# A change to a kernel

A Trainium2 kernel in raw Bass. Each change is traced through the code before it is run; then its result is given, and at the end why.

## The inputs

From the reference program:

~~~python
D_MODEL = 1024
BATCH = 1
SEQ = 256
DEPTH = 2
DEC_BATCH = 8
DEC_SEQ = 1
PAST_LEN = 256
PAGE_SIZE = 128
N_A_LAYERS = DEPTH // 2
N_B_LAYERS = DEPTH - N_A_LAYERS
N_DENSE = (DEPTH + 1) // 2
N_MOE = DEPTH // 2
GLA_HEADS = 4
GLA_KEY_DIM = D_MODEL // 2
GLA_VAL_DIM = D_MODEL
GLA_DK = GLA_KEY_DIM // GLA_HEADS
GLA_DV = GLA_VAL_DIM // GLA_HEADS
GLA_GATE_RANK = 16
GLA_GATE_NORM = 16.0
GLA_CHUNK = 64
GLA_IN_DIM = 2 * GLA_KEY_DIM + 2 * GLA_VAL_DIM + GLA_GATE_RANK
SB_HEADS = 16
SB_HEAD_DIM = D_MODEL // SB_HEADS
SB_QBLOCK = 128
SB_BIAS_INIT = -7.0
D_FF = 2816
N_EXPERTS = 8
TOP_K = 2
D_FF_EXPERT = 3584
EPS = 1e-6
kernel_name = "yoco_gla_stickbreaking_adaln_decoder_step"
~~~

The reference program's inputs, by name, type and shape:

~~~text
x_prompt: float32 [1, 256, 1024]
x_sample: float32 [8, 1, 1024]
cache_k: float32 [20, 128, 16, 64]
cache_v: float32 [20, 128, 16, 64]
state_gla: float32 [1, 8, 4, 128, 256]
page_table: int32 [8, 2]
c_prompt: float32 [1, 1024]
c_sample: float32 [8, 1024]
ada_w: float32 [2, 1024, 6144]
ada_b: float32 [2, 6144]
norm_mix: float32 [2, 1024]
norm_ffn: float32 [2, 1024]
gla_w_in: float32 [1, 1024, 3088]
gla_w_gate2: float32 [1, 16, 512]
gla_b_gate: float32 [1, 512]
gla_norm: float32 [1, 256]
gla_w_out: float32 [1, 1024, 1024]
kv_norm: float32 [1024]
kv_ada_w: float32 [1024, 2048]
kv_ada_b: float32 [2048]
kv_w: float32 [1024, 2048]
sb_w_q: float32 [1, 1024, 1024]
sb_b: float32 [1, 16]
sb_w_out: float32 [1, 1024, 1024]
ffn_w_gate_up: float32 [1, 1024, 5632]
ffn_w_down: float32 [1, 2816, 1024]
moe_w_router: float32 [1, 1024, 8]
moe_b_router: float32 [1, 8]
moe_w_gate_up: float32 [1, 8, 1024, 7168]
moe_w_down: float32 [1, 8, 3584, 1024]
final_norm: float32 [1024]
final_ada_w: float32 [1024, 2048]
final_ada_b: float32 [2048]
~~~

## The kernel

This version passes the check below. Parts that the changes do not touch are left out, as marked.

~~~python
from contextlib import ExitStack
import concourse.bass as bass
from concourse import mybir
ALU = mybir.AluOpType
ACT = mybir.ActivationFunctionType
AX = mybir.AxisListType
F32 = mybir.dt.float32
F32R = mybir.dt.float32r
U32 = mybir.dt.uint32
I32 = mybir.dt.int32
P = 128
D = 1024
KC = D // P
TP = 256
NB = 8
T = TP + NB
TT = 3
TOK = [P, P, NB]
NC9 = 1 + NB
STRIP = 32
STRIPS = P // STRIP
GH, DK, DV, C = 4, 128, 256, 64
# ... lines 23 to 25 left out
SH, SD = 16, 64
PAGES = 2
FF, FE, NE = 2816, 3584, 8
FFC, FEC = FF // P, FE // P
DOWN_ROWS = -(-FFC // KC)
# ... lines 31 to 34 left out
RING = 3
UNITS = 4
QUART = 1024
# ... lines 38 to 46 stand in the diff
IN_OF = {MIX0: IN_GLA, FFN0: IN_FFN, MIX1: IN_Q, KV: IN_KV}
SHORT, SHORT_IN = list(IN_OF), list(IN_OF.values())
LONG_NO = {MIX0: 0, FFN1: 1, FINAL: 2}
ROOT_NO = {MIX0: 0, FFN0: 1, MIX1: 2, FFN1: 3, FINAL: 4}
SHIFT = {MIX0: 0, FFN0: 24, KV: 96, MIX1: 48, FFN1: 72, FINAL: 112}
SCALE = {MIX0: 8, FFN0: 32, KV: 104, MIX1: 56, FFN1: 80, FINAL: 120}
GAIN = {MIX0: 0, FFN0: 16, KV: 32, MIX1: 8, FFN1: 24, FINAL: 40}
GATE = {MIX0: 16, FFN0: 40, MIX1: 64, FFN1: 88}
# ... lines 55 to 61 left out
ADA_BANKS = [[banks for start, banks in ADA_GROUPS if start <= i][-1][i % 2] for i in range(len(ADA_ORDER))]
# ... lines 63 to 73 left out
SLOT_AT, BEFORE = [], []
for tile in STREAM:
    SLOT_AT.append(SLOT_AT[TILE_AT[STAYS[tile]]] if tile in STAYS else (SLOT_AT[-1] + 1) % RING if SLOT_AT else 0)
    BEFORE.append(max((n for n, s in enumerate(SLOT_AT[:-1]) if s == SLOT_AT[-1]), default=None))
# ... lines 78 to 91 stand in the diff
UNIT_AT = {t: 4 * n for n, t in enumerate(SPLIT)}
# ... lines 93 to 108 left out
def build(nc, A, O, cap=0):
    y_prompt, y_sample, k_prompt, v_prompt, gla_prompt, k_sample, v_sample, gla_sample = O
    ctx = ExitStack()
    with ctx:
        def sb(name, shape, dt=F32):
            return ctx.enter_context(nc.sbuf_tensor(name, shape, dt))
        def sem(name):
            return ctx.enter_context(nc.semaphore(name))
# ... lines 117 to 119 left out
        stage = ExitStack()
# ... lines 121 to 123 left out
        stage = ExitStack()
        e_ring = [stage.enter_context(nc.sbuf_tensor(f"e_ring{i}", [P, TILE], F32)) for i in range(2)]
# ... lines 126 to 139 left out
        ident = sb("ident", [P, P])
        ones = sb("ones", [P, P])
        neg_after = sb("neg_after", [P, P])
        before = sb("before", [P, P])
# ... lines 144 to 152 left out
        psum = ctx.enter_context(nc.psum_tensor("psum", [P, 8 * 512], F32))
        pb = [psum[:, i * 512:(i + 1) * 512] for i in range(8)]
        stages = ctx.enter_context(ExitStack())
        def st_sb(stage, name, shape, dt=F32):
            return stage.enter_context(nc.sbuf_tensor(name, shape, dt))
        hh = st_sb(stages, "hh", [P, KC, T], F32R)
        hl = st_sb(stages, "hl", [P, KC, T], F32R)
        stage = ExitStack()
# ... lines 161 to 163 left out
        def piece(at, shape, work=work):
# ... lines 165 to 173 left out
        crow, at = piece(0, [NC9, D])
        csilu, at = piece(at, [NC9, D])
        at = 0
        la, at = piece(at, [P, GH, T])
# ... lines 178 to 182 left out
        cum, at = piece(at, [P, 32, HALF])
        qd, at = piece(at, [P, 32, HALF])
        kd, at = piece(at, [P, 32, HALF])
        qo, at = piece(at, [P, 16, HALF])
        ko, at = piece(at, [P, 16, HALF])
        qe, at = piece(at, [P, GH, TP])
        dec, at = piece(at, [P, 16])
# ... lines 190 to 192 left out
        rT, at = piece(at, [GR, T])
        ktok, at = piece(at, [P, 2, GH * DK])
        st, at = piece(at, [P, 8, C])
# ... lines 196 to 199 left out
        k_rows, at = piece(at, [P, NB, DK])
        restart, _ = piece(at, [P, TP])
        rows_kv, at = piece(at, [P, 3 * P])
        ss_o, at = piece(at, [P, 2 * GH + 1])
# ... lines 204 to 211 left out
        stage = ExitStack()
# ... lines 213 to 217 left out
        stage = ExitStack()
        kvq = st_sb(stage, "kvq", [P, 24, T])
        work3 = st_sb(stage, "work3", [P, WORK3])
        kvtok, at = piece(0, [P, TT, 2 * D], work3)
        q_row, at = piece(at, [P, D], work3)
        q_rows = [h[:].rearrange("p k t -> p (k t)")[:, i * D:(i + 1) * D] for i in range(2)] + [q_row]
        p_buf, at = piece(at, [P, 2, 2, 384], work3)
        l_buf, at = piece(at, [P, 2, 2, 384], work3)
        zs, at = piece(at, [P, PAGES, NB, STRIP], work3)
        ls, at = piece(at, [P, PAGES, NB, SH], work3)
        own_v, at = piece(at, [P, 8, SD], work3)
        qs_tok, at = piece(at, [NB, D], work3)
        own, at = piece(at, [P, 8], work3)
        sel_own, at = piece(at, [P, STRIPS], work3)
# ... lines 232 to 244 left out
        stage = ExitStack()
# ... lines 246 to 267 left out
        e_ring += [st_sb(stage, "e_ring2", [P, TILE])] + [ring[slot] for slot in OLD_SLOTS]
        gathered = ExitStack()
        x_tok = st_sb(gathered, "x_tok", [P, 2, D])
# ... lines 271 to 280 stand in the diff
        square_sum = st_sb(gathered, "square_sum", [P, 2])
        squares_s = st_sb(gathered, "squares_s", [P, NB])
        gathered.close()
        last_kept = y_g[0:KC, 0:3 * P]
        back = [ring[0][:, t * 2 * D:(t + 1) * 2 * D].rearrange("p (c d) -> p c d", c=2) for t in range(2)]
# ... lines 286 to 292 stand in the diff
        stage.close()
        def sel(b):
            return ident[0:NB, b:b + 1].to_broadcast([NB, P])
        S = {}
# ... lines 297 to 318 left out
              "tile_used", "xe_turned", "xe_act_kept", "xe_dve_kept", "gate_up_kept", "e_silu", "turned",
# ... lines 320 to 343 left out
        lands, count = [], [0] * RING
# ... lines 345 to 347 left out
        e_loaded = new_loaded + [loaded[slot] for slot in OLD_SLOTS]
        E_LAND0 = [16 * 2, 16 * TT, 1] + [count[slot] for slot in OLD_SLOTS]
# ... lines 350 to 357 left out
        def quarter(raw, kind, j, ks=4):
# ... lines 359 to 363 left out
        def unit(v, kind, n, ks=4):
# ... lines 365 to 382 left out
        def landed(eng, kind, i):
# ... lines 384 to 394 stand in the diff
        def rows(w, lo, n, c0=0, c1=D):
            return w[lo:lo + n * P, c0:c1].rearrange("(k p) c -> p k c", p=P)
        @block.sync
        def _(eng):
# ... lines 399 to 401 left out
            for n, (kind, i) in enumerate(STREAM):
                dst, landing = ring[SLOT_AT[n]], loaded[SLOT_AT[n]]
# ... lines 404 to 409 left out
                if kind in ("k_cache", "v_cache"):
                    cache = A["cache_k" if kind == "k_cache" else "cache_v"].rearrange("n s h d -> n s (h d)")
                    for j in range(4):
                        b, page = 2 * i + j // 2, j % 2
                        eng.dma_start(dst[:, j * D:(j + 1) * D], cache[pages[b, page]]).then_inc(landing, 16)
                    continue
                c = i * 512
                if kind == "ada":
# ... lines 418 to 420 left out
                    eng.dma_start(cols8(dst), rows(w, 0, KC, c, c + 512)).then_inc(landing, 16)
# ... lines 422 to 426 left out
                elif kind == "ffn_down":
                    half, r = i // DOWN_ROWS, i % DOWN_ROWS
                    k = chunks_of(kind, i)
                    eng.dma_start(cols8(dst)[:, 0:k, :], rows(A["ffn_w_down"][0], r * D, k, half * 512,
                                                              half * 512 + 512)).then_inc(landing, 16)
                else:
                    w = {"gla_in": A["gla_w_in"][0], "gla_out": A["gla_w_out"][0], "kv": A["kv_w"],
                         "sb_q": A["sb_w_q"][0], "sb_out": A["sb_w_out"][0]}[kind]
# ... lines 435 to 454 stand in the diff
                if j >= E_RING - RING:
# ... lines 456 to 470 stand in the diff
            eng.memset(ones[:], 1.0).then_inc(S["consts"], 1)
            eng.memset(ident[:], 0.0).then_inc(S["consts"], 1)
            eng.memset(neg_ones[:], -1.0).then_inc(S["consts"], 1)
            eng.wait_ge(S["consts"], 3)
            eng.affine_select(out=ident[:], in_=ident[:], compare_op=ALU.not_equal, fill=1.0, base=0,
# ... lines 476 to 512 left out
            src = A["state_gla"][0].rearrange("b h k v -> b k h v")
            dst = gla_sample[0].rearrange("b h k v -> b k h v")
# ... lines 515 to 533 left out
            for g in range(STRIPS):
                lo, at0 = g * STRIP, g % 2 * 2 + g // 2
# ... lines 536 to 568 left out
            def expert_rows(e):
                eng.indirect_dma_start(xe_rows[:], None, h_rows,
# ... lines 571 to 579 stand in the diff
            eng.wait_ge(S["most_ready"], 1)
            busiest = eng.value_load(most[0:1, 0:1], min_val=0, max_val=T)
            with eng.If(busiest <= cap):
# ... lines 583 to 585 left out
                eng.wait_ge(S["rows_placed"], 5)
                eng.wait_ge(S["xe_turned"], 2)
                expert_rows(1)
                eng.nop().then_inc(S["y_kept_free"], 1)
                for e in range(NE):
# ... lines 591 to 593 left out
                    eng.wait_ge(S["y_e_kept"], e + 1)
                    send_outputs(expert_out[e * CAP:(e + 1) * CAP, :], y_e)
                    eng.wait_ge(S["y_g_kept"], e + 1)
                    send_outputs(expert_gated[e * CAP:(e + 1) * CAP, :], y_g)
                    eng.wait_ge(S["y_e_sent"], 64 * (e + 1))
                    if e < NE - 1:
                        eng.nop().then_inc(S["y_kept_free"], 1)
                eng.wait_ge(S["tile_used"], NE * PER_E)
# ... lines 602 to 616 left out
        def _(eng):
# ... lines 618 to 702 left out
            def free_bank(n):
                if n >= 4:
                    who, value = empt[n - 4]
# ... lines 706 to 919 left out
            def later_sums(g):
# ... lines 921 to 925 left out
                for a in range(2):
                    last = eng.matmul(pb[2 * (g % 2) + a][:, 256:384], neg_ones[:], lg[:, a, P:2 * P], start=False, stop=True,
                                      skip_group_check=True)
                last.then_inc(S["rc_done"], 1)
            def values(g):
# ... lines 931 to 933 left out
                to = [pb[4][a * SD:(a + 1) * SD, 0:TP] for a in range(2)]
# ... lines 935 to 1021 left out
            for t in range(TT):
                n = TOK[t]
                to = pb[5][0:n, t * NE:(t + 1) * NE]
# ... lines 1025 to 1037 left out
            eng.wait_ge(S["rows_placed"], 1)
# ... lines 1039 to 1041 left out
            for lo, hi, value in ((1, 4, 3), (4, NE, 4)):
                eng.wait_ge(S["rows_placed"], value)
# ... lines 1044 to 1049 left out
            with eng.If(busiest <= cap):
                eng.wait_ge(S["last_gains"], 1)
                for n, row in enumerate((mod[:, GATE[FFN1]:GATE[FFN1] + KC, 0], gain[:, FINAL, :, 0],
# ... lines 1053 to 1130 stand in the diff
                    t, a = i // 2, i % 2
                    for j in range(4):
                        last = eng.transpose(pb[i][:, j * P:(j + 1) * P], x[:, 4 * a + j, t * P:(t + 1) * P], ident[:])
# ... lines 1134 to 1147 left out
            with eng.Else():
                eng.wait_ge(S["expert_rows"], 16)
                eng.wait_ge(S["down_kept"], 1)
                for t in range(TT):
                    n = TOK[t]
                    last = eng.transpose(pb[4][0:NE, t * P:t * P + n], gate_tok[0:n, t, :], ident[0:n, 0:n])
                last.then_inc(S["gateT_done"], 1)
                eng.wait_ge(S["gateT_kept"], 1)
                for e in range(NE):
# ... lines 1157 to 1194 stand in the diff
                    if i == 0:
# ... lines 1196 to 1203 left out
        def _(eng):
# ... lines 1205 to 1209 left out
            def split(m, late=False):
# ... lines 1211 to 1213 left out
                ks = chunks_of(kind, i)
# ... lines 1215 to 1468 left out
            eng.copy(lg8[:], pb[4][0:NE, 0:T]).then_inc(S["lg_kept"], 1)
            def keep_h_tok(i):
                t, a = i // 2, i % 2
                eng.wait_ge(S["h_tok_turned"], i + 1)
                eng.copy(h_tok[0:TOK[t], t, a * 512:(a + 1) * 512], pb[6 + i % 2][0:TOK[t], :]).then_inc(S["h_tok_kept"], 1)
# ... lines 1474 to 1486 left out
            eng.preload_act_table_set("silu_and_others")
# ... lines 1488 to 1520 stand in the diff
                    eng.copy(x_tok[:, i // 2, i % 2 * 512:(i % 2 + 1) * 512], pb[i]).then_inc(S["once_kept"], 1)
# ... lines 1522 to 1536 left out
                link(eng.copy(y_e[0:NB, :], psum[0:NB, 5 * 512:7 * 512]))
                eng.dma_start(y_sample.rearrange("b s d -> (b s) d"), y_e[0:NB, :]).then_inc(S["y_stored"], 16)
            with eng.Else():
                eng.wait_ge(S["gateT_done"], 1)
                eng.copy(gateT[:], pb[4][0:NE, 0:T]).then_inc(S["gateT_kept"], 1)
# ... lines 1542 to 1551 stand in the diff
                    t, a = i // 2, i % 2
                    eng.wait_ge(S["y_turned"], i + 1)
                    eng.copy(ytok[0:TOK[t], t, a * 512:(a + 1) * 512], pb[4 + i % 2][0:TOK[t], :]).then_inc(S["y_kept"], 1)
        @block.vector
        def _(eng):
# ... lines 1557 to 1561 left out
            def split(m, late=False):
# ... lines 1563 to 1565 left out
                ks = chunks_of(kind, i)
# ... lines 1567 to 1569 left out
                eng.tensor_tensor(unit(w_lo, kind, m, ks), quarter(slot(kind, i), kind, m % 4, ks),
                                  unit(w_hi, kind, m, ks), ALU.subtract).then_inc(S["lo_ready"], 1)
# ... lines 1572 to 1578 left out
            def ada_add(i):
                o = ADA_ORDER[i]
                eng.wait_ge(S["ada_turned"], i + 1)
                to, got = mod[:, 4 * o:4 * o + 4, :], pb[ADA_BANKS[i]].rearrange("p (k g c) -> p k c g", k=4, c=STRIP)
# ... lines 1583 to 1604 left out
            def gain_half(a):
                ks = slice(4 * a, 4 * a + 4)
# ... lines 1607 to 1684 left out
            def add_to_x(got, k, gate, parted, value):
                xs, ts = x[:, k, TP:T], tmp8[:, k, :]
                eng.scalar_tensor_tensor(x[:, k, 0:TP], got[:, 0:TP], mod[:, gate + k, 0:1], x[:, k, 0:TP], ALU.mult, ALU.add)
                eng.tensor_tensor(ts, got[:, TP:T], mod[:, gate + k, 1:NC9], ALU.mult).then_inc(parted, 1)
                eng.wait_ge(parted, value)
                return eng.tensor_tensor(xs, xs, ts, ALU.add)
# ... lines 1691 to 1981 left out
            eng.tensor_copy(row_from[0:CAP, 0:1], pb[4][0:CAP, 0:1]).then_inc(S["rows_placed"], 1)
# ... lines 1983 to 1992 left out
            with eng.If(busiest <= cap):
# ... lines 1994 to 2004 left out
                link(eng.tensor_scalar(slot_sum[:], slot_sum[:], ELSEWHERE, None, ALU.add))
# ... lines 2006 to 2040 stand in the diff
                    link(eng.scalar_tensor_tensor(x_tok[:, t, :], back[t][:, 0, :], w1[:, t:t + 1], x_tok[:, t, :], ALU.mult, ALU.add))
# ... lines 2042 to 2063 left out
            with eng.Else():
                steps[0] = branched
                eng.tensor_tensor(gate_tok[:], hit[:], per_expert(w1[:, 0:TT]), ALU.mult)
# ... lines 2067 to 2093 stand in the diff
         (1, NB, GH, DK, DV)]
def kernel(**inputs):
# ... lines 2096 to 2105 left out
    outs = [nc.dram_tensor(f"out_{i}", s, F32, kind="ExternalOutput").ap() for i, s in enumerate(_OUTS)]
# ... lines 2107 to 2109 left out
~~~

## The check

Each version is built for the chip and then run in the instruction-level simulator with its race detector on. The run must end, and the outputs must be finite and agree with the reference within bounds. A version can fail by a data race, a semaphore race, a deadlock, NaN or inf, wrong values, a read of memory that it has not written, or a refusal by the build. The simulator fills memory that was never written with NaN and refuses most reads of bytes that still belong to an earlier tile.

## Change 1, to the kernel above

~~~diff
--- before.py
+++ after.py
@@ -38,9 +38,8 @@
 AHEAD = UNITS - 1
 CAP = 96
 ROUNDS = 3
-FULL, REST = 256, 128
+OUT = D // (ROUNDS + 1)
 E_RING = 6
-PAIR = 2
 TILE = 4096
 MIX0, FFN0, MIX1, KV, FFN1, FINAL = range(6)
 IN_GLA, IN_GLA_OUT, IN_FFN, IN_Q, IN_KV, IN_SB_OUT = range(6)
@@ -78,14 +77,14 @@
 BASE = SLOT_AT[-1] + 1
 OLD_SLOTS = [(BASE + j) % RING for j in range(RING)]
 LAST_IN = [max(n for n, s in enumerate(SLOT_AT) if s == slot) for slot in OLD_SLOTS]
-PER_E = 21
-PER_BODY = PAIR * PER_E
-UP_TILES = 14
-GROUPS = ((0, 4, FULL), (4, 4, FULL), (8, 4, FULL), (12, 2, REST))
-GROUP_CHUNKS = (8, 8, 8, 4)
-CHUNK0 = (0, 8, 16, 24)
-TURN_AT = {4: 0, 8: 1, 12: 2, 14: 3}
-ROWS_TURN_AT = 18
+HALVES = ((0, 512), (2048, 384))
+HALF_TILES = 4
+UP_TILES = 4 * HALF_TILES
+DOWN_CHUNKS = (4, 4, 4, 4, 3, 3, 3, 3)
+PER_E = UP_TILES + len(DOWN_CHUNKS)
+CHUNKS = ((0, 8), (8, 8), (16, 12))
+TURN_AT = {9: 0, 11: 1, 17: 2}
+ROWS_TURN_AT = 21
 WORK = 13 * 1024 + 96
 WORK3 = WORK - 3 * P - SH
 SPLIT = [t for t in STREAM if t[0] not in ("k_cache", "v_cache", "ada")]
@@ -271,10 +270,12 @@
         row_bc = st_sb(gathered, "row_bc", [P, 3, D])
         xe_rows = st_sb(gathered, "xe_rows", [CAP, D])
         xe = st_sb(gathered, "xe", [P, KC, CAP])
-        picks = st_sb(gathered, "picks", [P, NE * TT, CAP], F32R)
+        routing = ExitStack()
+        picks = st_sb(routing, "picks", [P, NE * TT, CAP], F32R)
+        routing.close()
         at = st_sb(gathered, "at", [P, FEC, CAP])
-        silu_e = st_sb(gathered, "silu_e", [P, ROUNDS * FULL])
-        act_e = st_sb(gathered, "act_e", [P, ROUNDS * FULL])
+        silu_e = st_sb(gathered, "silu_e", [P, ROUNDS * 512])
+        act_e = st_sb(gathered, "act_e", [P, ROUNDS * 512])
         y_e = st_sb(gathered, "y_e", [P, D])
         y_g = st_sb(gathered, "y_g", [P, D])
         gate_s = st_sb(gathered, "gate_s", [NB, 2, NB])
@@ -286,7 +287,6 @@
         back.append(ring[1][:, 0:2 * D].rearrange("p (c d) -> p c d", c=2))
         gate_bc = st_sb(stage, "gate_bc", [P, NE, T])
         gateT = st_sb(stage, "gateT", [NE, T])
-        silu_m = st_sb(stage, "silu_m", [P, 2, T])
         gated = st_sb(stage, "gated", [P, 2, T])
         act_m = st_sb(stage, "act_m", [P, FEC, T])
         ytok = st_sb(stage, "ytok", [P, TT, D])
@@ -384,11 +384,9 @@
             n = TILE_AT[kind, i]
             eng.wait_ge(loaded[SLOT_AT[n]], lands[n])
         def expert_landed(eng, it, j):
-            n = j % E_RING
-            eng.wait_ge(e_loaded[n], it * (PER_BODY // E_RING * 16) + (E_LAND0[n] + 16 * (j // E_RING + 1)))
+            eng.wait_ge(e_loaded[j % E_RING], it * (PER_E // E_RING * 16) + (E_LAND0[j % E_RING] + 16 * (j // E_RING + 1)))
         def expert_cols(j, k, lo, n):
-            i = j % PER_E
-            width = 512 if i in (12, 13) else D
+            width = 4 * HALVES[j // (2 * HALF_TILES)][1] if j < UP_TILES else D
             return e_ring[j % E_RING][:, k * width + lo:k * width + lo + n]
         def cols8(tile, n=512):
             return tile[:, 0:KC * n].rearrange("p (k c) -> p k c", k=KC)
@@ -435,20 +433,20 @@
                     eng.dma_start(cols8(dst), rows(w, 0, KC, c, c + 512)).then_inc(landing, 16)
             up, down = A["moe_w_gate_up"][0], A["moe_w_down"][0]
             def load(j, it):
-                e, i = j // PER_E, j % PER_E
-                dst = e_ring[j % E_RING]
-                expert = it * PAIR + e
-                if i < 12:
-                    s, half = i % 4 // 2, i % 2
-                    c = s * FE + i // 4 * D
-                    src = up[expert, half * 512:(half + 1) * 512, c:c + D].rearrange("(k p) c -> p k c", p=P)
-                elif i < UP_TILES:
-                    c = (i - 12) * FE + 3 * D
-                    return cols8(dst), up[expert, :, c:c + 512].rearrange("(k p) c -> p k c", p=P)
+                expert, i = it + j // PER_E, j % PER_E
+                if i < UP_TILES:
+                    lo, width = HALVES[i // (2 * HALF_TILES)]
+                    s, k = i % (2 * HALF_TILES) // HALF_TILES, i % HALF_TILES * 2
+                    n = 2
+                    c = s * FE + lo
+                    src = up[expert, k * P:(k + n) * P, c:c + 4 * width]
                 else:
-                    lo = (i - UP_TILES) * 512
-                    src = down[expert, lo:lo + 512, :].rearrange("(k p) c -> p k c", p=P)
-                return dst[:].rearrange("p (k c) -> p k c", k=4), src
+                    n = DOWN_CHUNKS[i - UP_TILES]
+                    lo = sum(DOWN_CHUNKS[:i - UP_TILES]) * P
+                    width = OUT
+                    src = down[expert, lo:lo + n * P, :]
+                return (e_ring[j % E_RING][:, 0:n * 4 * width].rearrange("p (k c) -> p k c", k=n),
+                        src.rearrange("(k p) c -> p k c", p=P))
             eng.wait_ge(S["kv_stored"], 16 * 6)
             eng.wait_ge(S["unit_used"], NU)
             for j in range(E_RING):
@@ -456,15 +454,15 @@
                     eng.wait_ge(*read_out(*STREAM[LAST_IN[j - (E_RING - RING)]]))
                 to, src = load(j, 0)
                 eng.dma_start(to, src).then_inc(e_loaded[j], 16)
-            with eng.Fori(0, NE // PAIR - 1) as it:
-                for j in range(E_RING, PER_BODY + E_RING):
+            with eng.Fori(0, NE - 1) as it:
+                for j in range(E_RING, PER_E + E_RING):
                     to, src = load(j, it)
-                    value = eng.snap(it * PER_BODY + (j - E_RING + 1))
+                    value = eng.snap(it * PER_E + (j - E_RING + 1))
                     eng.wait_ge(S["tile_used"], value)
                     eng.dma_start(to, src).then_inc(e_loaded[j % E_RING], 16)
-            for j in range(E_RING, PER_BODY):
-                to, src = load(j, NE // PAIR - 1)
-                eng.wait_ge(S["tile_used"], (NE // PAIR - 1) * PER_BODY + (j - E_RING + 1))
+            for j in range(E_RING, PER_E):
+                to, src = load(j, NE - 1)
+                eng.wait_ge(S["tile_used"], (NE - 1) * PER_E + (j - E_RING + 1))
                 eng.dma_start(to, src).then_inc(e_loaded[j % E_RING], 16)
         @block.gpsimd
         def _(eng):
@@ -571,9 +569,9 @@
                                        bass.IndirectOffsetOnAxis(row_from[0:CAP, e:e + 1], 0)).then_inc(S["expert_rows"], 16)
             def send_outputs(to, of):
                 to = to[:, :]
-                strip = of[CAP:P, 0:ROUNDS * FULL].rearrange("p (r c) -> p r c", r=ROUNDS)
-                eng.dma_start(to[:, 0:ROUNDS * FULL], of[0:CAP, 0:ROUNDS * FULL]).then_inc(S["y_e_sent"], 16)
-                eng.dma_start(to[:, ROUNDS * FULL:D].rearrange("(r p) c -> p r c", p=STRIP), strip).then_inc(S["y_e_sent"], 16)
+                strip = of[CAP:P, 0:ROUNDS * OUT].rearrange("p (r c) -> p r c", r=ROUNDS)
+                eng.dma_start(to[:, 0:ROUNDS * OUT], of[0:CAP, 0:ROUNDS * OUT]).then_inc(S["y_e_sent"], 16)
+                eng.dma_start(to[:, ROUNDS * OUT:D].rearrange("(r p) c -> p r c", p=STRIP), strip).then_inc(S["y_e_sent"], 16)
             eng.wait_ge(S["h_rows_sent"], 16 * TT)
             eng.wait_ge(S["rows_placed"], 2)
             expert_rows(0)
@@ -1053,78 +1051,80 @@
                                          mod[:, SHIFT[FINAL]:SHIFT[FINAL] + KC, 0])):
                     last = eng.transpose(pb[2][0:KC, n * P:(n + 1) * P], row, ident[:])
                 last.then_inc(S["once_turned"], 1)
-                def turn_rows():
+                def turn_rows(bank0):
                     for a in range(2):
                         for k in range(4):
-                            last = eng.transpose(pb[a][:, k * CAP:(k + 1) * CAP], xe_rows[:, (4 * a + k) * P:(4 * a + k + 1) * P],
+                            last = eng.transpose(pb[bank0 + a][:, k * CAP:(k + 1) * CAP], xe_rows[:, (4 * a + k) * P:(4 * a + k + 1) * P],
                                                  ident[0:CAP, 0:CAP])
                         last.then_inc(S["xe_turned"], 1)
-                def turn(g):
-                    bank0, width = 3 * (g % 2), GROUPS[g][2]
-                    for c in range(GROUP_CHUNKS[g]):
-                        r, lo = c * P // width, c * P % width
-                        to = pb[bank0 + c // 4][:, c % 4 * CAP:(c % 4 + 1) * CAP]
+                def turn(part):
+                    lo, n = CHUNKS[part]
+                    bank0 = 0 if part == 2 else 6
+                    base, width = HALVES[lo // 16]
+                    for c in range(lo, lo + n):
+                        r, at0 = divmod(c * P - base, width)
+                        to = pb[bank0 + (c - lo) // 4][:, (c - lo) % 4 * CAP:((c - lo) % 4 + 1) * CAP]
                         if r < ROUNDS:
-                            last = eng.transpose(to, act_e[0:CAP, r * width + lo:r * width + lo + P], ident[0:CAP, 0:CAP])
+                            last = eng.transpose(to, act_e[0:CAP, r * width + at0:r * width + at0 + P], ident[0:CAP, 0:CAP])
                             continue
                         for s in range(ROUNDS):
-                            last = eng.transpose(to[:, s * STRIP:(s + 1) * STRIP], act_e[CAP:P, s * width + lo:s * width + lo + P],
+                            last = eng.transpose(to[:, s * STRIP:(s + 1) * STRIP], act_e[CAP:P, s * width + at0:s * width + at0 + P],
                                                  ident[CAP:P, CAP:P])
                     last.then_inc(S["turned"], 1)
                 def rounds(outs, tokens, j, k, width, first, stop, opens=(0, 1, 2)):
                     for r in range(ROUNDS):
                         start = first and r in opens
                         w, rest = expert_cols(j, k, r * width, width), expert_cols(j, k, ROUNDS * width, width)
-                        eng.matmul(outs[r][0:64, :], tokens[:, 0:64], w, start=start, stop=stop, skip_group_check=True)
-                        eng.matmul(outs[r][64:CAP, :], tokens[:, 64:CAP], w, start=start, stop=stop, skip_group_check=True)
+                        for g in range(ROUNDS):
+                            strip = slice(g * STRIP, (g + 1) * STRIP)
+                            eng.matmul(outs[r][strip, :], tokens[:, strip], w, start=start, stop=stop, skip_group_check=True)
                         last = eng.matmul(outs[r][CAP:P, :], tokens[:, r * STRIP:(r + 1) * STRIP], rest, start=start, stop=stop,
                                           skip_group_check=True)
                     return last
-                down_outs = [psum[:, (6 * 512 + r * FULL):(6 * 512 + (r + 1) * FULL)] for r in range(ROUNDS)]
+                down_outs = [psum[:, 6 * 512 + r * OUT:6 * 512 + (r + 1) * OUT] for r in range(ROUNDS)]
                 eng.wait_ge(S["expert_rows"], 16)
-                turn_rows()
+                turn_rows(6)
                 eng.wait_ge(S["once_kept"], 1)
-                with eng.Fori(0, NE // PAIR) as it:
-                    for e in range(PAIR):
-                        def of(per, n):
-                            return it * (PAIR * per) + (e * per + n)
-                        eng.wait_ge(S["xe_act_kept"], of(1, 1))
-                        eng.wait_ge(S["xe_dve_kept"], of(1, 1))
-                        for i in range(PER_E):
-                            j = e * PER_E + i
-                            if i < UP_TILES:
-                                g = min(i // 4, 3)
-                                first, n_tiles, width = GROUPS[g]
-                                if i == first and g == 1:
-                                    eng.wait_ge(S["rows_placed"], 5)
-                                if i == first and g >= 2:
-                                    eng.wait_ge(S["at_act_kept"], of(4, g - 1))
-                                    eng.wait_ge(S["at_dve_kept"], of(3, g - 1))
-                                expert_landed(eng, it, j)
-                                s = (i - first) * 2 // n_tiles
-                                outs = [pb[3 * (g % 2) + r][:, s * FULL:s * FULL + width] for r in range(ROUNDS)]
-                                ks = range(KC) if n_tiles == 2 else range((i - first) % 2 * 4, (i - first) % 2 * 4 + 4)
-                                for n, k in enumerate(ks):
-                                    last = rounds(outs, xe[:, k, :], j, n, width, k == 0, k == KC - 1)
-                            else:
-                                i0 = i - UP_TILES
-                                if i0 == 0:
-                                    eng.wait_ge(S["y_kept_free"], of(1, 1))
-                                    eng.wait_ge(S["at_act_kept"], of(4, 3))
-                                    eng.wait_ge(S["at_dve_kept"], of(3, 3))
-                                if i0 == 6:
-                                    eng.wait_ge(S["at_act_kept"], of(4, 4))
-                                expert_landed(eng, it, j)
-                                for k in range(4):
-                                    c = 4 * i0 + k
-                                    last = rounds(down_outs, at[:, c, :], j, k, FULL, c == 0, c == FEC - 1, opens=(0, 2))
-                            last.then_inc(S["tile_used"], 1)
-                            if i in TURN_AT:
-                                eng.wait_ge(S["gate_up_kept"], of(4, TURN_AT[i] + 1))
-                                turn(TURN_AT[i])
-                            if i == ROWS_TURN_AT:
-                                eng.wait_ge(S["expert_rows"], it * (PAIR * 16) + (e * 16 + 32))
-                                turn_rows()
+                for e in range(NE):
+                    eng.wait_ge(S["xe_act_kept"], e + 1)
+                    eng.wait_ge(S["xe_dve_kept"], e + 1)
+                    for j in range(PER_E):
+                        if j < UP_TILES:
+                            half, s, tile = j // (2 * HALF_TILES), j % (2 * HALF_TILES) // HALF_TILES, j % HALF_TILES
+                            if tile == 0 and s == 0 and e + half >= 1:
+                                eng.wait_ge(S["e_silu"], 2 * e + half)
+                            if tile == 0 and s == 1 and e + half >= 1:
+                                eng.wait_ge(S["gate_up_kept"], 2 * e + half)
+                            if tile == 0 and s == 1 and e + half == 0:
+                                eng.wait_ge(S["rows_placed"], 5)
+                            expert_landed(eng, e, j)
+                            width = HALVES[half][1]
+                            outs = [pb[3 * s + r][:, 0:width] for r in range(ROUNDS)]
+                            for n in range(2):
+                                k = 2 * tile + n
+                                last = rounds(outs, xe[:, k, :], j, n, width, k == 0, k == KC - 1)
+                        else:
+                            i = j - UP_TILES
+                            if i in (0, 4):
+                                eng.wait_ge(S["at_act_kept"], 3 * e + 2 + i // 4)
+                                eng.wait_ge(S["at_dve_kept"], 3 * e + 2 + i // 4)
+                            expert_landed(eng, e, j)
+                            for k in range(DOWN_CHUNKS[i]):
+                                c = sum(DOWN_CHUNKS[:i]) + k
+                                last = rounds(down_outs, at[:, c, :], j, k, OUT, c == 0, c == FEC - 1, opens=(0, 2))
+                        last.then_inc(S["tile_used"], 1)
+                        if j in TURN_AT:
+                            part = TURN_AT[j]
+                            eng.wait_ge(S["gate_up_kept"], 2 * e + 1 + part // 2)
+                            if part == 0 and e >= 1:
+                                eng.wait_ge(S["y_e_kept"], e)
+                            if part == 1:
+                                eng.wait_ge(S["at_act_kept"], 3 * e + 1)
+                                eng.wait_ge(S["at_dve_kept"], 3 * e + 1)
+                            turn(part)
+                        if j == ROWS_TURN_AT:
+                            eng.wait_ge(S["expert_rows"], 16 * (e + 2))
+                            turn_rows(3)
                 eng.wait_ge(S["xe_act_kept"], NE + 1)
                 eng.wait_ge(S["xe_dve_kept"], NE + 1)
                 for i in range(4):
@@ -1157,38 +1157,34 @@
                     if e >= 2:
                         eng.wait_ge(S["gbc_kept"], e - 1)
                     eng.matmul(pb[6 + e % 2][:, 0:T], sel(e), gateT[:], start=True, stop=True).then_inc(S["gbc_done"], 1)
-                with eng.Fori(0, NE // PAIR) as it:
-                    for e in range(PAIR):
-                        def of(per, n):
-                            return it * (PAIR * per) + (e * per + n)
-                        for n in range(FEC):
-                            g = n // 8
-                            first, n_tiles, width = GROUPS[g]
-                            if n % 8 == 0:
-                                for i in range(first, first + n_tiles):
-                                    expert_landed(eng, it, e * PER_E + i)
+                with eng.Fori(0, NE) as it:
+                    for part in range(4):
+                        half, s = part // 2, part % 2
+                        tiles = range(part * HALF_TILES, (part + 1) * HALF_TILES)
+                        for j in tiles:
+                            expert_landed(eng, it, j)
+                        lo, n_chunks = ((0, 16), (16, 12))[half]
+                        for n in range(lo, lo + n_chunks):
                             if n >= 2:
-                                eng.wait_ge(S["pair_kept"], of(FEC, n - 1))
+                                eng.wait_ge(S["pair_kept" if s else "pair_silu"], it * FEC + (n - 1))
                             else:
-                                eng.wait_ge(S["down_kept"], of(56, 1))
-                            for s in range(2):
-                                for k in range(KC):
-                                    i = first + s * n_tiles // 2 + (k // 4 if n_tiles == 4 else 0)
-                                    w = expert_cols(e * PER_E + i, k % 4 if n_tiles == 4 else k, n % 8 * P, P)
-                                    last = eng.matmul(pb[2 * (n % 2) + s][:, 0:T], w, h[:, k, :], start=k == 0, stop=k == KC - 1)
-                                last.then_inc(S["gate_half_done" if s == 0 else "pair_done"], 1)
-                        eng.wait_ge(S["pair_kept"], of(FEC, FEC))
-                        for i in range(7):
-                            j = e * PER_E + UP_TILES + i
-                            expert_landed(eng, it, j)
-                            for dc in range(8):
-                                n = 8 * i + dc
-                                if n >= 4:
-                                    eng.wait_ge(S["down_kept"], of(56, n - 2))
-                                for k in range(4):
-                                    last = eng.matmul(pb[n % 4][:, 0:T], expert_cols(j, k, dc * P, P), act_m[:, 4 * i + k, :],
-                                                      start=k == 0, stop=k == 3)
-                                last.then_inc(S["down_done"], 1)
+                                eng.wait_ge(S["down_kept"], it * 64 + 1)
+                            for k in range(KC):
+                                last = eng.matmul(pb[2 * s + n % 2][:, 0:T], expert_cols(tiles[k // 2], k % 2, (n - lo) * P, P),
+                                                  h[:, k, :], start=k == 0, stop=k == KC - 1)
+                            last.then_inc(S["pair_done" if s else "gate_half_done"], 1)
+                    eng.wait_ge(S["pair_kept"], it * FEC + FEC)
+                    for i in range(8):
+                        j, c0 = UP_TILES + i, sum(DOWN_CHUNKS[:i])
+                        expert_landed(eng, it, j)
+                        for dc in range(8):
+                            n = 8 * i + dc
+                            if n >= 4:
+                                eng.wait_ge(S["down_kept"], it * 64 + (n - 2))
+                            for k in range(DOWN_CHUNKS[i]):
+                                last = eng.matmul(pb[n % 4][:, 0:T], expert_cols(j, k, dc * P, P), act_m[:, c0 + k, :],
+                                                  start=k == 0, stop=k == DOWN_CHUNKS[i] - 1)
+                            last.then_inc(S["down_done"], 1)
                 sum_squares(FINAL)
                 for i in range(2 * TT):
                     t, a = i // 2, i % 2
@@ -1488,33 +1484,35 @@
             eng.wait_ge(S["most_ready"], 1)
             busiest = eng.value_load(most[0:1, 0:1], min_val=0, max_val=T)
             with eng.If(busiest <= cap):
-                def keep_rows(count):
+                def keep_rows(count, bank=3):
                     eng.wait_ge(S["xe_turned"], count)
-                    eng.copy(xe[:, 0:4, :], pb[0][:, 0:4 * CAP].rearrange("p (k c) -> p k c", k=4)).then_inc(S["xe_act_kept"], 1)
+                    eng.copy(xe[:, 0:4, :], pb[bank][:, 0:4 * CAP].rearrange("p (k c) -> p k c", k=4)).then_inc(S["xe_act_kept"], 1)
                 eng.wait_ge(S["once_turned"], 1)
                 eng.copy(last_kept, pb[2][0:KC, 0:3 * P]).then_inc(S["once_kept"], 1)
                 eng.wait_ge(S["once_kept"], 1)
                 eng.dma_start(last_rows.rearrange("n (k p) -> k n p", p=P),
                               last_kept.rearrange("k (n p) -> k n p", n=3)).then_inc(S["last_sent"], 16)
-                keep_rows(1)
-                with eng.Fori(0, NE // PAIR) as it:
-                    for e in range(PAIR):
-                        def of(per, n):
-                            return it * (PAIR * per) + (e * per + n)
-                        for g, (first, n_tiles, width) in enumerate(GROUPS):
-                            eng.wait_ge(S["tile_used"], of(PER_E, first + n_tiles))
-                            if g >= 1:
-                                eng.wait_ge(S["gate_up_kept"], of(4, g))
-                            gates = psum[:, 3 * (g % 2) * 512:3 * (g % 2 + 1) * 512].rearrange("p (r c) -> p r c", r=ROUNDS)
-                            eng.activation(silu_e[:, 0:ROUNDS * width].rearrange("p (r c) -> p r c", r=ROUNDS), gates[:, :, 0:width],
-                                           ACT.Silu).then_inc(S["e_silu"], 1)
-                            eng.wait_ge(S["turned"], of(4, g + 1))
-                            eng.copy(at[:, CHUNK0[g]:CHUNK0[g] + 4, :], pb[3 * (g % 2)][:, 0:4 * CAP]
-                                     .rearrange("p (k c) -> p k c", k=4)).then_inc(S["at_act_kept"], 1)
-                        keep_rows(of(2, 3))
-                        eng.wait_ge(S["tile_used"], of(PER_E, PER_E))
-                        eng.wait_ge(S["y_kept_free"], of(1, 1))
-                        eng.copy(y_e[:, 0:ROUNDS * FULL], psum[:, 6 * 512:6 * 512 + ROUNDS * FULL]).then_inc(S["y_e_kept"], 1)
+                keep_rows(1, 6)
+                def keep_turned(bank, lo):
+                    return eng.copy(at[:, lo:lo + 4, :], pb[bank][:, 0:4 * CAP].rearrange("p (k c) -> p k c", k=4))
+                with eng.Fori(0, NE) as it:
+                    for half in range(2):
+                        width = HALVES[half][1]
+                        eng.wait_ge(S["tile_used"], it * PER_E + (half * 2 + 1) * HALF_TILES)
+                        if half == 1:
+                            eng.wait_ge(S["gate_up_kept"], it * 2 + 1)
+                        eng.activation(silu_e[:, 0:ROUNDS * width].rearrange("p (r c) -> p r c", r=ROUNDS),
+                                       psum[:, 0:ROUNDS * 512].rearrange("p (r c) -> p r c", r=ROUNDS)[:, :, 0:width],
+                                       ACT.Silu).then_inc(S["e_silu"], 1)
+                        for part in ((0, 1), (2,))[half]:
+                            eng.wait_ge(S["turned"], it * 3 + (part + 1))
+                            if part == 2:
+                                keep_turned(2, 24)
+                            keep_turned((6, 6, 0)[part], CHUNKS[part][0]).then_inc(S["at_act_kept"], 1)
+                    keep_rows(it * 2 + 3)
+                    eng.wait_ge(S["tile_used"], it * PER_E + PER_E)
+                    eng.wait_ge(S["y_kept_free"], it + 1)
+                    eng.copy(y_e[:, 0:ROUNDS * OUT], psum[:, 6 * 512:6 * 512 + ROUNDS * OUT]).then_inc(S["y_e_kept"], 1)
                 eng.preload_act_table_set("sqrt_and_others")
                 for i in range(4):
                     eng.wait_ge(S["once_turned"], i + 2)
@@ -1542,10 +1540,12 @@
                 for e in range(NE):
                     eng.wait_ge(S["gbc_done"], e + 1)
                     eng.copy(gate_bc[:, e, :], pb[6 + e % 2][:, 0:T]).then_inc(S["gbc_kept"], 1)
-                with eng.Fori(0, NE // PAIR) as it:
-                    for n in range(PAIR * FEC):
-                        eng.wait_ge(S["gate_half_done"], it * (PAIR * FEC) + (n + 1))
-                        eng.activation(silu_m[:, n % 2, :], pb[2 * (n % 2)][:, 0:T], ACT.Silu).then_inc(S["pair_silu"], 1)
+                with eng.Fori(0, NE) as it:
+                    for n in range(FEC):
+                        if n == 0:
+                            eng.wait_ge(S["down_kept"], it * 64 + 1)
+                        eng.wait_ge(S["gate_half_done"], it * FEC + (n + 1))
+                        eng.activation(act_m[:, n, :], pb[n % 2][:, 0:T], ACT.Silu).then_inc(S["pair_silu"], 1)
                 eng.wait_ge(S["experts_done"], 1)
                 norm(FINAL, splits=False)
                 for i in range(6):
@@ -2006,35 +2006,34 @@
                 eng.tensor_copy(row_back[:], slot_sum[:])
                 eng.wait_ge(S["rows_found"], 2)
                 eng.tensor_copy(row_from[0:CAP, 1:NE], pb[3][0:CAP, 2:2 * NE].rearrange("p (e n) -> p e n", n=2)[:, :, 0]).then_inc(S["rows_placed"], 1)
-                def keep_rows(count):
+                def keep_rows(count, bank=4):
                     eng.wait_ge(S["xe_turned"], count)
-                    eng.tensor_copy(xe[:, 4:KC, :], pb[1][:, 0:4 * CAP].rearrange("p (k c) -> p k c", k=4)).then_inc(S["xe_dve_kept"], 1)
+                    eng.tensor_copy(xe[:, 4:KC, :], pb[bank][:, 0:4 * CAP].rearrange("p (k c) -> p k c", k=4)).then_inc(S["xe_dve_kept"], 1)
                 def gate_rows():
-                    most_cols = ROUNDS * FULL
+                    most_cols = ROUNDS * OUT
                     eng.tensor_tensor(y_g[0:CAP, 0:most_cols], y_e[0:CAP, 0:most_cols], row_bc[0:CAP, 0, 0:most_cols], ALU.mult)
                     strip = [v[CAP:P, 0:most_cols].rearrange("p (r c) -> p r c", r=ROUNDS) for v in (y_g, y_e)]
                     return eng.tensor_tensor(strip[0], strip[1], row_bc[CAP:P, 0, most_cols:D].unsqueeze(1)
-                                             .to_broadcast([STRIP, ROUNDS, FULL]), ALU.mult)
-                keep_rows(2)
+                                             .to_broadcast([STRIP, ROUNDS, OUT]), ALU.mult)
+                keep_rows(2, 7)
                 eng.wait_ge(S["last_spread"], 48)
-                with eng.Fori(0, NE // PAIR) as it:
-                    for e in range(PAIR):
-                        def of(per, n):
-                            return it * (PAIR * per) + (e * per + n)
-                        for g, (first, n_tiles, width) in enumerate(GROUPS):
-                            eng.wait_ge(S["tile_used"], of(PER_E, first + n_tiles))
-                            eng.wait_ge(S["e_silu"], of(4, g + 1))
-                            ups = psum[:, 3 * (g % 2) * 512:3 * (g % 2 + 1) * 512].rearrange("p (r c) -> p r c", r=ROUNDS)
-                            by_round = lambda v: v[:, 0:ROUNDS * width].rearrange("p (r c) -> p r c", r=ROUNDS)
-                            eng.tensor_tensor(by_round(act_e), by_round(silu_e), ups[:, :, FULL:FULL + width],
-                                              ALU.mult).then_inc(S["gate_up_kept"], 1)
-                            if GROUP_CHUNKS[g] > 4:
-                                eng.wait_ge(S["turned"], of(4, g + 1))
-                                eng.tensor_copy(at[:, CHUNK0[g] + 4:CHUNK0[g] + 8, :], pb[3 * (g % 2) + 1][:, 0:4 * CAP]
-                                                .rearrange("p (k c) -> p k c", k=4)).then_inc(S["at_dve_kept"], 1)
-                        keep_rows(of(2, 4))
-                        eng.wait_ge(S["y_e_kept"], of(1, 1))
-                        gate_rows().then_inc(S["y_g_kept"], 1)
+                with eng.Fori(0, NE) as it:
+                    for half in range(2):
+                        width = HALVES[half][1]
+                        by_round = lambda v: v[:, 0:ROUNDS * width].rearrange("p (r c) -> p r c", r=ROUNDS)
+                        eng.wait_ge(S["tile_used"], it * PER_E + (half + 1) * 2 * HALF_TILES)
+                        eng.wait_ge(S["e_silu"], it * 2 + (half + 1))
+                        eng.tensor_tensor(by_round(act_e), by_round(silu_e),
+                                          psum[:, 3 * 512:6 * 512].rearrange("p (r c) -> p r c", r=ROUNDS)[:, :, 0:width],
+                                          ALU.mult).then_inc(S["gate_up_kept"], 1)
+                        for part in ((0, 1), (2,))[half]:
+                            eng.wait_ge(S["turned"], it * 3 + (part + 1))
+                            lo = CHUNKS[part][0] + 4
+                            eng.tensor_copy(at[:, lo:lo + 4, :], pb[(7, 7, 1)[part]][:, 0:4 * CAP]
+                                            .rearrange("p (k c) -> p k c", k=4)).then_inc(S["at_dve_kept"], 1)
+                    keep_rows(it * 2 + 4)
+                    eng.wait_ge(S["y_e_kept"], it + 1)
+                    gate_rows().then_inc(S["y_g_kept"], 1)
                 for t in range(2):
                     eng.wait_ge(S[f"y_back{t}"], 32)
                     eng.wait_ge(S["once_kept"], 5)
@@ -2067,27 +2066,27 @@
                 link(eng.tensor_tensor(slot_of_hit[:, 0, :, :], hit2[:], per_expert(w2[:, 0:TT]), ALU.mult))
                 eng.tensor_tensor(gate_tok[:], gate_tok[:], slot_of_hit[:, 0, :, :], ALU.add).then_inc(S["down_kept"], 1)
                 eng.wait_ge(S["gbc_kept"], NE)
-                with eng.Fori(0, NE // PAIR) as it:
-                    for e in range(PAIR):
-                        def of(per, n):
-                            return it * (PAIR * per) + (e * per + n)
-                        for n in range(FEC):
-                            eng.wait_ge(S["pair_done"], of(FEC, n + 1))
-                            eng.tensor_tensor(gated[:, n % 2, :], pb[2 * (n % 2) + 1][:, 0:T], gate_bc[:, it * PAIR + e, :],
-                                              ALU.mult).then_inc(S["gated_ready"], 1)
-                            eng.wait_ge(S["gated_ready"], of(FEC, n + 1))
-                            eng.wait_ge(S["pair_silu"], of(FEC, n + 1))
-                            eng.tensor_tensor(act_m[:, n, :], silu_m[:, n % 2, :], gated[:, n % 2, :],
-                                              ALU.mult).then_inc(S["pair_kept"], 1)
-                            if n % 8 == 7 or n == FEC - 1:
-                                eng.nop().then_inc(S["tile_used"], GROUPS[n // 8][1])
-                        for n in range(56):
-                            eng.wait_ge(S["down_done"], of(56, n + 1))
-                            eng.wait_ge(S["down_kept"], of(56, n + 1))
-                            add_to_x(pb[n % 4], n % 8, GATE[FFN1], S["down_part"], of(56, n + 1)).then_inc(S["down_kept"], 1)
-                            if n % 8 == 7:
-                                eng.nop().then_inc(S["tile_used"], 1)
-                eng.wait_ge(S["down_kept"], NE * 56 + 1)
+                with eng.Fori(0, NE) as it:
+                    for n in range(FEC):
+                        if n in (0, 16):
+                            eng.wait_ge(S["pair_silu"], it * FEC + (16 if n == 0 else FEC))
+                            eng.nop().then_inc(S["tile_used"], HALF_TILES)
+                        eng.wait_ge(S["pair_done"], it * FEC + (n + 1))
+                        eng.tensor_tensor(gated[:, n % 2, :], pb[2 + n % 2][:, 0:T], gate_bc[:, it, :],
+                                          ALU.mult).then_inc(S["gated_ready"], 1)
+                        eng.wait_ge(S["gated_ready"], it * FEC + (n + 1))
+                        eng.wait_ge(S["pair_silu"], it * FEC + (n + 1))
+                        eng.tensor_tensor(act_m[:, n, :], act_m[:, n, :], gated[:, n % 2, :],
+                                          ALU.mult).then_inc(S["pair_kept"], 1)
+                        if n in (15, FEC - 1):
+                            eng.nop().then_inc(S["tile_used"], HALF_TILES)
+                    for n in range(64):
+                        eng.wait_ge(S["down_done"], it * 64 + (n + 1))
+                        eng.wait_ge(S["down_kept"], it * 64 + (n + 1))
+                        add_to_x(pb[n % 4], n % 8, GATE[FFN1], S["down_part"], it * 64 + (n + 1)).then_inc(S["down_kept"], 1)
+                        if n % 8 == 7:
+                            eng.nop().then_inc(S["tile_used"], 1)
+                eng.wait_ge(S["down_kept"], NE * 64 + 1)
                 eng.nop().then_inc(S["experts_done"], 1)
                 norm(FINAL)
 _OUTS = [(1, TP, D), (NB, 1, D), (1, TP, SH, SD), (1, TP, SH, SD), (1, 1, GH, DK, DV), (NB, 1, SH, SD), (NB, 1, SH, SD),
~~~

### Trace

1. Hunks in order.
 - Constants: `OUT` = 1024 // 4 = 256 replaces `FULL`. `PAIR` goes. `PER_E` becomes 16 + 8 = 24, with new `HALVES`, `CHUNKS`, `TURN_AT`, `ROWS_TURN_AT`.
 - Buffers: `picks` sits in a nested stack closed at once, so `at` takes its bytes. `silu_e` and `act_e` widen to 1536 columns. `silu_m` goes.
 - `expert_landed`, `expert_cols`, `load` and the sync loops get new tile shapes and counts. `send_outputs` is renamed only.
 - PE gathered path: gates in banks 0-2, ups in 3-5, turns in 6-7 or 0-2, first row turn in 6-7, later ones in 3-4. The loop over experts is unrolled and the PE wait on `y_kept_free` goes.
 - PE `Else`: gate chunks of a half first, then up chunks, 64 down steps.
 - ACT and DVE: matching reads in both branches. `Else` writes Silu into `act_m`.

2. Tile geometry. 4·512 + 4·384 = 3584 = FE. A first-half tile holds 2·2048 = 4096 elements, a second-half tile 2·1536 = 3072, and a down tile 4·1024 or 3·1024. `DOWN_CHUNKS` sums to 28 = FEC. Each fits `TILE`, and `expert_cols` uses the same widths (2048, 1536, 1024).

3. Ring counts. 24 % 6 = 0, so slot j % 6 does not drift. Each expert adds 4·16 = 64 per slot, as `PER_E // E_RING * 16` says. Load j = 6 at `it` = 0 waits `tile_used` 1; j = 29 loads tile 5 of the next expert and waits 24, the last use of tile 23. The tail at `it` = 7 starts at 7·24 + 1 = 169, the use of that expert's tile 0. DMA source and matmul reader agree.

4. SBUF overlap. `picks` is 24·96·4 = 9216 B and `at` 28·96·4 = 10752 B, so of the buffers in `gathered` only `at` covers it. Can `at` be written while `picks` is read? The first `at` copy waits `turned` 1. PE raises that at j = 9 of expert 0, after `eng.wait_ge(S["rows_placed"], 5)` at j = 4, which DVE raises after consuming the routing matmuls. PE completes matmuls in program order according to the Trainium skill's TensorE page, so its own reads are over. The visible order closes it; the writers of `picks` are left out. Space: the two wider buffers add 6144 B, sharing saves 9216 B, so the peak does not rise.

5. Start of the gathered path. `turn_rows(6)` writes banks 6 and 7, which ACT last read in `keep_h_tok`. PE has waited `expert_rows` 16, whose gather follows `h_rows_sent`; the lines that tie that to `h_tok_kept` are left out, but `h_tok` is what it sends. `keep_rows(1, 6)` and `keep_rows(2, 7)` match the banks. Banks 0-2 wait `once_kept` 1, covering `pb[2]`. Banks 3-5 wait `rows_placed` 5, covering DVE's read of `pb[3]`.

6. Expert 0, up phase. After j = 3 `tile_used` is 4 and ACT reads banks 0-2; after j = 7 it is 8, and DVE multiplies with banks 3-5 once `e_silu` is 1. j = 8 rewrites banks 0-2 after `e_silu` 1; j = 12 rewrites 3-5 after `gate_up_kept` 1. ACT's second Silu waits `tile_used` 12 and `gate_up_kept` 1, so neither is its bank read early nor `silu_e` overwritten early.

7. Turns. Part 0 at j = 9 goes to 6-7, part 1 at j = 11 to the same banks after `at_act_kept` 1 and `at_dve_kept` 1. Part 2 at j = 17 waits `gate_up_kept` 2, which implies both Silu reads of banks 0-2. Chunk 25 gives divmod(25·128 − 2048, 384) = (3, 0), the strip round, correct. ACT takes banks 2 and 0, DVE bank 1. Does the uncounted `keep_turned(2, 24)` finish before the counted copy? ACT is strict FIFO on the skill's PSUM page, and `gate_rows` leaves its first multiply uncounted in the same way. DVE rewrites `act_e` for half 1 only after `turned` 2, so part 1 has been read.

8. Down phase. j = 16 waits 3e + 2 on both kept semaphores: 16 chunks ready and banks 6-7 emptied. j = 20 waits 3e + 3 before chunk 16. DVE reaches that through `turned` 3, issued at j = 17, so there is no cycle. Row turns at j = 21 into 3-4 follow `gate_up_kept` 2e + 2.

9. The removed PE wait on `y_kept_free`. Could banks 6-7 be overwritten while ACT copies `y_e`? Expert e ≥ 1 waits `y_e_kept` e before part 0. ACT still waits `y_kept_free` `it + 1` before rewriting `y_e`, so the outgoing DMAs are protected.

10. Next expert. e = 1 waits `xe_act_kept` 2 and `xe_dve_kept` 2; banks 0-2 were emptied by the j = 20 wait, and 3-5 wait `gate_up_kept` 2. At e = 7 the row wait is 144, equal to the old 3·32 + 16 + 32.

11. Accumulation. Three 32-column matmuls plus the strip cover four quadrants. With `opens=(0, 2)` round 0 clears every quadrant of bank 6, so round 1 overwrites first; round 2 clears bank 7. Output starts 0, 32, 64, 96 are legal column tiles.

12. `Else`. Gate chunk n uses bank n % 2 after `pair_silu` n − 1, up chunk n bank 2 + n % 2 after `pair_kept` n − 1. Tiles 6 and 7 need `tile_used` 2, and DVE gives 4 after `pair_silu` 16, before waiting on any up chunk. Those nops follow waits proving PE finished. ACT rewrites `act_m` only after `down_kept` `it * 64 + 1`, and n = 63 ends on 8·64 + 1.

13. Tail. The x transposes use banks 0-3, released by the last `at` and `xe` waits. The y_sample banks' waits are left out; banks 5 and 6 last held up and down outputs before too.

14. No unclosed access was found. The riskiest is `at` over `picks`, closed by `rows_placed` 5 ahead of `turned`; the next is bank reuse of 6-7, closed by `y_e_kept` e. The forecast is a pass, with doubt kept for the left-out routing lines.

Verdict before the run: it passes the check (chance of passing: 80 in 100).

### Result

The version passed the check.

## Why change 1 passed

A near version failed with a semaphore race:

~~~text
SemaphoreRace: Activation (I-14646) increments semaphore 228:tile_used from 24 to 28 and is not ordered after SP (I-16890)'s wait for it >= 24, which can be met by DVE (I-16791) (incremented it to 24) and also by this update: on hardware the wait may pass after either.
~~~

From that version to this one (the hunks that bear on the fault; 8 others are left out):

~~~diff
--- before.py
+++ after.py
@@ -1546,6 +1547,4 @@
                         eng.wait_ge(S["gate_half_done"], it * FEC + (n + 1))
                         eng.activation(act_m[:, n, :], pb[n % 2][:, 0:T], ACT.Silu).then_inc(S["pair_silu"], 1)
-                        if n in (15, FEC - 1):
-                            eng.nop().then_inc(S["tile_used"], HALF_TILES)
                 eng.wait_ge(S["experts_done"], 1)
                 norm(FINAL, splits=False)
@@ -2070,4 +2069,7 @@
                 with eng.Fori(0, NE) as it:
                     for n in range(FEC):
+                        if n in (0, 16):
+                            eng.wait_ge(S["pair_silu"], it * FEC + (16 if n == 0 else FEC))
+                            eng.nop().then_inc(S["tile_used"], HALF_TILES)
                         eng.wait_ge(S["pair_done"], it * FEC + (n + 1))
                         eng.tensor_tensor(gated[:, n % 2, :], pb[2 + n % 2][:, 0:T], gate_bc[:, it, :],
~~~

The easiest place to break was `tile_used` in the `Else` branch, which SP waits on before reloading a ring slot. The near version raised it from two engines: ACT with `eng.nop().then_inc(S["tile_used"], HALF_TILES)` after n = 15 and `FEC - 1`, DVE for up and down tiles.

One expert adds 4 + 4 + 4 + 4 + 8 = 24. SP's wait for 24 is the load j = 29 at `it` = 0. DVE's last down nop brings the count to 24, and ACT's first nop for the next expert takes it to 28. ACT waits `down_kept` `it * 64 + 1` (65), which `add_to_x` raises before DVE's nop, and `gate_half_done`, whose matmuls need only the loads j = 24 to 27, issued after SP's waits for 19 to 22. So nothing orders ACT's update with that nop or with SP's wait for 24. By the message's rule, two unordered increments can meet one wait.

This version deletes ACT's nop; DVE waits `eng.wait_ge(S["pair_silu"], it * FEC + (16 if n == 0 else FEC))` and raises `tile_used` itself. All `Else` increments now come from DVE in program order, and the gathered branch raises it from PE alone.

No deadlock follows: the early nop gives 4 before any `pair_done` wait, while tiles 6 and 7 need 2; at n = 16 the count becomes 12, while tiles 12 to 15 need 7 to 10.

The trace in hindsight. The forecast was right. Step 12 came nearest: its counts for the early DVE nops hold, but it asked only about progress and finished reads, not which engines raise `tile_used`. Step 3 computed the very wait that failed in the near version, 24 for j = 29, without that question. The pass therefore rests partly on a risk the trace did not name. Step 7's order for `keep_turned(2, 24)` rests on strict FIFO, which speaks of queue order; completion order of ACT is an inference. Steps 4, 5 and 13 rest on left-out lines, and 13 partly on earlier use; the pass does not settle them.

To carry over. When a change splits a stage so that tiles are released earlier, list every engine that increments the release semaphore: where a second engine's increment can also meet a wait that the first one's meets, order it after that wait or after the increments that wait counts, move it to the first engine behind a wait, or give it a semaphore of its own.
